# A change to a kernel

A Trainium2 kernel in raw Bass. Each change is traced through the code before it is run; then its result is given, and at the end why.

## The inputs

From the reference program:

~~~python
D_MODEL = 1024
BATCH = 1
SEQ = 256
DEPTH = 2
M_HEADS = 4
M_QK = 64
M_V = 128
M_WIDTH = M_HEADS * M_V
CONV_W = 4
A_HEADS = 8
A_HEAD_DIM = 64
A_WIDTH = A_HEADS * A_HEAD_DIM
Q_RANK = 256
KV_RANK = 128
IDX_HEADS = 8
IDX_DIM = 64
TOPK_MAX = 256
R_HEADS = 4
R_QK = 128
R_V = 128
R_WIDTH = R_HEADS * R_V
CHUNK = 128
Q_BLOCK = 128
N_BUCKETS = 32
MAX_DISTANCE = 128
ROPE_BASE = 10000.0
EPS = 1e-6
D_FF = -(((-8 * D_MODEL) // 3) // 256) * 256
IN_SPLITS = (M_HEADS * M_QK, M_HEADS * M_QK, M_WIDTH, M_HEADS, M_HEADS, M_WIDTH,
             Q_RANK, IDX_DIM, IDX_HEADS, KV_RANK,
             R_HEADS * R_QK, R_HEADS * R_QK, R_WIDTH, R_WIDTH,
             D_MODEL, D_MODEL, D_MODEL)
D_IN = sum(IN_SPLITS)
DEPTH_2 = 1
F32 = jnp.float32
PLE_DIM = 256
A_WIDTH_2 = A_HEADS * A_HEAD_DIM
MOBA_BLOCK = 256
MOBA_TOPK = 3
MOBA_QCHUNK = 16
SSD_D_INNER = D_MODEL
SSD_HEAD_DIM = 64
SSD_HEADS = SSD_D_INNER // SSD_HEAD_DIM
SSD_GROUPS = 2
SSD_D_STATE = 128
SSD_CONV = 4
def setup_inputs(seed=0):
    out = dict(first_inputs(seed))
    for name, value in second_inputs(seed + 1).items():
        if name != "x":
            out[name + "_2"] = value
    return out
def setup_inputs(seed=0):
    import zlib
    import numpy as np
    out = dict(_drawn_inputs(seed))
    spreads = {}
    factors = {'m_ibias': 64.0,
     'm_norm_g': 2.814,
     'a_kvnorm_g': 2.682,
     'd_skip_2': 9.285,
     'ssd_norm_g_2': 3.303,
     'b_rg_2': 14.205,
     'b_re_2': 19.499,
     'final_norm_g_2': 8.099,
     'conv_b_2': 2.892,
     'ffn_norm_g_2': 3.348}
    for name, (base, spread) in spreads.items():
        noise = np.random.default_rng([zlib.crc32(name.encode()), seed]).standard_normal(out[name].shape)
        drawn = base * np.exp(spread * noise) if base else spread * noise
        out[name] = jnp.asarray(drawn.astype(out[name].dtype))
    for name, factor in factors.items():
        out[name] = (out[name] * factor).astype(out[name].dtype)
    return out
~~~

## The kernel

This version passes the check below. Parts that the changes do not touch are left out, as marked.

~~~python
import math
from contextlib import ExitStack, contextmanager
import numpy as np
import concourse.bass as bass
from concourse import mybir
F32 = mybir.dt.float32
F32R = mybir.dt.float32r
ALU = mybir.AluOpType
ACT = mybir.ActivationFunctionType
AX = mybir.AxisListType
P = 128
SEQ = 256
TT = SEQ // P
D = 1024
KT = D // P
LAYERS = 2
EPS = 1e-6
QK = 2
QC = 512
RING = 3
# ... lines 21 to 30 left out
GLU = 256
# ... lines 32 to 38 left out
FRONT_Q = LAYERS * LAYER_Q + SECOND_Q
# ... lines 40 to 43 left out
DEPTH = 12
SLOT_ROWS = P * (POSITIONS + WIDE)
# ... lines 46 to 54 left out
(S_N1, S_N2, S_NS, S_CW, S_CB, S_DTB, S_AL, S_DS, S_BR, S_SW, S_END) = (
    0, 8, 16, 24, 72, 84, 100, 116, 132, 152, 152 + 8 * 36)
# ... lines 57 to 59 left out
    def up(self, k=1):
        self.n += k
        return self.reg + self.n
    def back(self, k):
        return self.reg + self.n - k
# ... lines 65 to 86 left out
WHOLE = frozenset([gate_up_at(-1, g) + j for g in range(2) for j in range(4)]
# ... lines 88 to 93 left out
SPLIT_AT = [i for i in range(MOE_Q) if i not in WHOLE]
# ... lines 95 to 114 left out
def program(nc, stream, const, small_in, x_in, onehot, relb, scratch, skewed, alibi, gains, p_in, experts, route_tab, blank, xs_rows, y_rows, out, per):
    ctx = ExitStack()
    with ctx:
# ... lines 118 to 133 left out
        hT = sb("hT", [P, 2, KT, SEQ], F32R)
        xn = sb("xn", [P, TT, D])
        bias = sb("bias", [P, HEADS_A, WIN])
        mixT = sb("mixT", [P, 3, 2, 4, SEQ], F32R)
# ... lines 138 to 141 left out
        tiny = sb("tiny", [P, 1024])
# ... lines 143 to 148 left out
        def ar(at, *shape):
            n = int(np.prod(shape))
            v = arena[:, at:at + n]
            if len(shape) == 2:
                return v.rearrange("p (a b) -> p a b", b=shape[1])
            if len(shape) == 3:
                return v.rearrange("p (a b c) -> p a b c", b=shape[1], c=shape[2])
            if len(shape) == 4:
                return v.rearrange("p (a b c d) -> p a b c d", b=shape[1], c=shape[2], d=shape[3])
            return v
# ... lines 159 to 165 left out
        K1 = 1024
# ... lines 167 to 189 left out
        bank = [ctx.enter_context(nc.psum_tensor(f"bank{i}", [P, 512], F32)) for i in range(8)]
        LIN, TR, AB = bank[0:2], bank[2:4], bank[4:8]
# ... lines 192 to 198 left out
        s_tr = sem("tr_full")
        s_th = sem("tr_hi")
        s_td = sem("tr_read")
        s_ab = sem("mix_full")
        s_ad = sem("mix_read")
# ... lines 204 to 206 left out
        s_nx = sem("normed")
        s_arg = sem("exp_arg")
# ... lines 209 to 219 left out
        s_sm = sem("small_in")
# ... lines 221 to 243 left out
        s_grow = sem("gain_row_in")
        s_scat = sem("rows_scattered")
        s_rows = sem("rows_in")
        s_ycopy = sem("outputs_copied")
        s_ystore = [sem("outputs_stored_even"), sem("outputs_stored_odd")]
# ... lines 249 to 255 stand in the diff
        qkT2 = ar(10 * K1 + 16, 2, 4, SEQ)
        v2 = ar(12 * K1 + 16, TT, 512)
        cb = ar(13 * K1 + 16, 2, WIN)
        mixT8 = mixT[:, 0:2].rearrange("p m a k t -> p (m a k t)").rearrange("p (a k t) -> p a k t", a=2, k=KT)
        bflat = bias[:].rearrange("p h w -> p (h w)")
        gain1 = gates_flat[:, 0:D]
        gain2 = bflat[:, 0:D]
        p_tok = bflat[:, D:D + 512].rearrange("p (t d) -> p t d", t=TT)
# ... lines 264 to 268 left out
        heT2 = mixT[:, 2].rearrange("p a k t -> p (a k t)")[:, 2 * QK * SEQ:4 * QK * SEQ].rearrange("p (a k t) -> p a k t", a=2, k=QK)
        h2T = logits[:].rearrange("p h w -> p (h w)")[:, D:3 * D].rearrange("p (k t) -> p k t", k=KT)
        hE = [hT, mixT8]
        xf = [v[:].rearrange("p s w -> p (s w)")[:, 0:4 * P].rearrange("p (k t) -> p k t", k=4) for v in (wexp, prob)]
        back = [raw[:, 0, :], raw[:, 1, :], raw[:, 2, :], logits[:].rearrange("p h w -> p (h w)")[:, 0:D]]
# ... lines 274 to 283 left out
        pT = wexp[:].rearrange("p s w -> p (s w)")[:, 512:512 + QK * SEQ].rearrange("p (k t) -> p k t", k=QK)
# ... lines 285 to 288 left out
        def slot(s):
            at = TT * GLU * 2 + (s % DEPTH) * QK * QC
            return arena[:, at:at + QK * QC]
        def staged(p):
            return xn[:] if tiles_of(p) == TT else xn[:, p % 2:p % 2 + 1, :]
        def tn(at, *shape):
            n = int(np.prod(shape))
            v = tiny[:, at:at + n]
            if len(shape) == 2:
                return v.rearrange("p (a b) -> p a b", b=shape[1])
            return v
        g16 = tn(64, TT, 16)
        gif = tn(96, TT, 8)
        acol, mcol = tn(176, TT, 4), tn(184, TT, 4)
# ... lines 303 to 305 left out
        dt, da, cs = tn(624, TT, 16), tn(656, TT, 16), tn(688, TT, 16)
# ... lines 307 to 319 left out
        def _(sp):
# ... lines 321 to 323 left out
            sp.dma_start(small[:], small_in[0]).then_inc(s_sm, 16)
            for i in range(1, RING):
                sp.dma_start(raw[:, i], stream[i]).then_inc(s_raw[i], 16)
            def load(r):
                for i in range(RING):
                    src = stream[r * RING + i]
                    sp.wait_ge(s_hi, r * RING + (i + 1 - RING))
                    sp.wait_ge(s_lo, r * RING + (i + 1 - RING))
                    sp.dma_start(raw[:, i], src).then_inc(s_raw[i], 16)
# ... lines 333 to 354 left out
            def expert_load(s, src):
# ... lines 356 to 361 left out
                sp.dma_start(slot(s), src).then_inc(s_slot[s % DEPTH], 16)
# ... lines 363 to 406 left out
            for t in range(TT):
                sp.wait_ge(s_x, 2 * (LAYERS + 2) + 1 + t)
# ... lines 409 to 411 left out
        def _(pe):
            lo, tr, ab = Count(s_lo), Count(s_td), Count(s_ad)
            la, ld, nx, rot = Count(s_la), Count(s_ld), Count(s_nx), Count(s_rot)
# ... lines 415 to 428 left out
            def product(lhs, nk, reader, between=None, feed=None, fed=False, each=None):
                if feed and not fed:
                    transposed(feed[0], KT // 2)
                for k0 in range(0, nk, QK):
                    if feed:
                        if k0 == QK:
                            feed[1]()
                        if 0 < k0 and k0 + QK < nk:
                            transposed(feed[0], QK, k0 + QK)
                        pe.wait_ge(s_td, tr.back(1 if k0 + QK < nk else 0))
                    hi, lw = quarter()
                    for t in range(TT):
                        if k0 == 0:
                            claim(t, reader)
                        for k in range(QK):
                            for n, (a, w) in enumerate(((0, hi), (1, hi), (0, lw))):
                                mm = pe.matmul(LIN[t][:, :], lhs[:, a, k0 + k, t * P:(t + 1) * P], w[:, k, :],
                                               start=(k0 + k == 0 and n == 0), stop=(k0 + k == nk - 1 and n == 2))
                        if t == 0 and k0 + QK == nk:
                            mm.then_inc(s_lin, 1)
                    mm.then_inc(s_used, 1)
                    if between and k0 + QK == nk // 2:
                        between()
                    if each:
                        each(k0 // QK)
            def tr_bank():
                f = tr.up()
                if tr.n > 2:
                    pe.wait_ge(s_td, f - 2)
                return TR[(tr.n - 1) % 2]
# ... lines 459 to 463 left out
            def transposed(src, nk, first=0):
                for k0 in range(first, first + nk, 2):
                    b = tr_bank()
                    for k in range(2):
                        for t in range(TT):
                            mm = pe.transpose(b[:, k * SEQ + t * P:k * SEQ + (t + 1) * P], src(t, k0 + k), ident)
                    mm.then_inc(s_tr, 1)
# ... lines 471 to 483 left out
            def layer(l):
                product(hT, KT, "act", feed=(x_cols, lambda: pe.wait_ge(s_x, xr.up())), fed=True)
# ... lines 486 to 490 left out
                def small_by_feature():
                    pe.wait_ge(s_nx, nx.up())
# ... lines 493 to 578 left out
                pe.wait_ge(s_ad, ab.back(0))
# ... lines 580 to 584 left out
                def m_by_feature():
                    pe.wait_ge(s_nx, nx.up())
                    transposed(lambda t, k: m_out[:, t, k, 0:P], 4)
                def r_by_feature():
                    pe.wait_ge(s_nx, nx.up())
# ... lines 590 to 603 left out
                pe.wait_ge(s_ad, ab.back(0))
# ... lines 605 to 626 left out
            def next_nx():
                pe.wait_ge(s_nx, nx.up())
            def y_by_feature():
                next_nx()
                transposed(y_cols, KT // 2)
            def attention(latent):
                held = []
                def turned(h):
# ... lines 635 to 637 left out
                    mm.then_inc(s_tr, 1)
# ... lines 639 to 662 left out
                def out():
# ... lines 664 to 667 left out
                    pe.wait_ge(s_ad, ab.back(0))
# ... lines 669 to 676 left out
            def seed():
                pe.wait_ge(s_ad, ab.back(0))
# ... lines 679 to 681 left out
            def hidden(later=0):
# ... lines 683 to 687 left out
                mm.then_inc(s_tr, 1)
# ... lines 689 to 723 left out
            def small_columns(n):
                pe.wait_ge(s_ad, ab.back(0))
# ... lines 726 to 730 left out
            def second():
                product(hT, KT, "act", feed=(x_cols, lambda: pe.wait_ge(s_x, xr.up())), fed=True)
                pe.wait_ge(s_nx, nx.up())
# ... lines 734 to 744 left out
                product(hT, KT, "act", between=token_tiles(0))
                product(hT, KT, "act", between=token_tiles(1))
                product(hT, KT, "act", between=token_tiles(0))
                def decay_rows():
                    pe.wait_ge(s_nx, nx.up())
                    b = tr_bank()
                    for t in range(TT):
                        mm = pe.transpose(b[0:16, t * P:(t + 1) * P], da[:, t, :], ident)
                    mm.then_inc(s_tr, 1)
                def decay_columns():
                    pe.wait_ge(s_nx, nx.up())
                    b = tr_bank()
# ... lines 757 to 759 left out
                    mm.then_inc(s_tr, 1)
                product(hT, KT, "act", between=decay_rows)
                product(hT, KT, "act", between=decay_columns)
                pe.wait_ge(s_act, acts.up(3))
                for t in range(TT):
                    for i in range(2):
                        b = tr_bank()
                        for k in range(4):
                            mm = pe.transpose(b[:, k * P:(k + 1) * P], xbcT[i][:, k, t * P:(t + 1) * P], ident)
                        mm.then_inc(s_tr, 1)
                for g in range(2):
                    scores(ab_bank(), 0, xbcT[2][:, g, :], xbcT[2][:, 2 + g, :]).then_inc(s_ab, 1)
# ... lines 772 to 778 left out
                for g in range(4):
# ... lines 780 to 784 left out
                    if g == 0:
                        pe.wait_ge(s_nx, nx.up())
                    for h in range(4 * g, 4 * g + 4):
                        pe.wait_ge(s_pp, pp.up())
                        weighted(b, P * (h % 4), 64, prob[:, h % SLOTS],
                                 lambda s: xdt[:, s, 64 * h:64 * h + 64]).then_inc(s_pv, 1)
                step, last = attention(latent=False)
# ... lines 792 to 807 stand in the diff
                free.clear()
                pe.wait_ge(s_x, xr.up())
                product(hT, KT, "act", feed=(x_cols, lambda: pe.wait_ge(s_x, xr.up())))
                product(hT, KT, "act")
            def router():
                b = ab_bank()
# ... lines 814 to 835 left out
            def gate_up(p, g, j, only=None):
                s = gate_up_at(p, g) + j
                n, split = tiles_of(p), s not in WHOLE
                if split:
# ... lines 840 to 845 left out
                for t in range(n) if only is None else (only,):
                    b = LIN[t] if n == TT else LIN[g]
                    at = slice(t * P, (t + 1) * P)
# ... lines 849 to 852 left out
                    for k in range(QK):
                        if not split:
# ... lines 855 to 862 left out
                if only != 0:
                    mm.then_inc(s_used if split else s_whole, 1)
            def hidden_turned(p, g):
                pe.wait_ge(s_made, made_before(p, g) + tiles_of(p))
                b = tr_bank()
                for k in range(QK):
                    for t in range(tiles_of(p)):
                        at = (k * tiles_of(p) + t) * P
                        mm = pe.transpose(b[:, at:at + P], he[:, t, k * P:(k + 1) * P], ident)
                mm.then_inc(s_tr, 1)
# ... lines 873 to 895 left out
            def rows_turned(p, i):
# ... lines 897 to 905 left out
                mm.then_inc(s_tr, 1)
                ready[p].append(tr.back(0))
            def last_turned():
# ... lines 909 to 912 left out
                mm.then_inc(s_tr, 1)
# ... lines 914 to 932 left out
            def experts_pe():
# ... lines 934 to 949 left out
                pe.wait_ge(s_ad, ab.back(0))
# ... lines 951 to 995 left out
        def _(act):
            hi = Count(s_hi)
            used, lin, tr, ab, raws = Count(s_used), Count(s_lin), Count(s_tr), Count(s_ab), [Count(s) for s in s_raw]
# ... lines 999 to 1003 left out
            def high():
# ... lines 1005 to 1007 left out
                src = raw[:, s, :]
                if hi.n < FRONT_Q:
                    act.wait_ge(s_raw[s], raws[s].up(16))
                else:
                    at = SPLIT_AT[hi.n - FRONT_Q]
                    act.wait_ge(s_slot[at % DEPTH], 16 * (at // DEPTH + 1))
                    src = slot(at)
# ... lines 1015 to 1017 left out
                act.activation(w_hi[:, s, :], src, ACT.Copy).then_inc(s_hi, 1)
            def unit(n, read=None, first=None, mid=None, feed=None, fed=False, early=None):
                if feed:
                    dst, gain = feed
                    if not fed:
                        split(dst, KT // 2, gain)
                    high()
                    split(dst, QK, gain, KT // 2)
                    high()
                    split(dst, QK, gain, KT // 2 + QK)
                    if early:
                        early()
                    made = 2
                else:
                    made = n // 2 if mid else 0
                    for _ in range(made):
                        high()
                    if mid:
                        mid()
                if read is None:
                    for _ in range(n - made):
                        high()
                    pos.up(n)
                    lin.up()
                    return
                for _ in range(n - 1 - made):
                    high()
                if first:
                    first()
                act.wait_ge(s_lin, lin.up())
                read(0).then_inc(s_la, 1)
                act.wait_ge(s_used, pos.up(n))
                read(1).then_inc(s_la, 1)
                high()
            def roots(n, at=0):
                act.wait_ge(s_var, var.up())
                act.activation(tiny[:, 16:16 + n], tiny[:, at:at + n], ACT.Sqrt).then_inc(s_std, 1)
            def split(dst, nk, gain=None, start=0):
                for k0 in range(start, start + nk, 2):
                    act.wait_ge(s_tr, tr.up())
                    b = TR[(tr.n - 1) % 2]
                    if gain is None:
                        act.activation(dst[:, 0, k0:k0 + 2, :].rearrange("p k t -> p (k t)"), b[:, :], ACT.Copy).then_inc(s_th, 1)
                    else:
                        for k in range(2):
                            i = act.activation(dst[:, 0, k0 + k, :], b[:, k * SEQ:(k + 1) * SEQ], ACT.Copy,
                                               scale=small[:, gain + k0 + k:gain + k0 + k + 1])
                        i.then_inc(s_th, 1)
            def exp(dst, src, scale=1.0, func=ACT.Exp):
                act.wait_ge(s_arg, arg.up())
                act.activation(dst, src, func, scale=scale).then_inc(s_exp, 1)
# ... lines 1069 to 1077 left out
            def layer(l):
# ... lines 1079 to 1090 left out
                def conv_silu():
                    act.wait_ge(s_arg, arg.up())
# ... lines 1093 to 1098 left out
                unit(4, lambda t: act.activation(mo[:, t, :], LIN[t][:, :], ACT.Sigmoid, scale=inv(t)),
                     mid=lambda: exp(tn(192, 8), tn(184, 8), -1.0))
# ... lines 1101 to 1130 left out
            def attend_latent():
# ... lines 1132 to 1134 left out
                for j in range(2):
                    act.wait_ge(s_ab, ab.up())
                    dst = mixT[:, 2, 0, 2 * j:2 * j + 2, :].rearrange("p k t -> p (k t)")
                    act.activation(dst, AB[ad.n % 4][:, :], ACT.Copy).then_inc(s_th, 1)
# ... lines 1139 to 1155 left out
            def hidden_high(dst=heT):
                act.wait_ge(s_tr, tr.up())
                act.activation(dst[:, 0].rearrange("p k t -> p (k t)"), TR[(tr.n - 1) % 2][:, :], ACT.Copy).then_inc(s_th, 1)
            xs_parts = xs_rows.rearrange("(n a p) d -> a n p d", a=4, p=P // 4)
            def feed_forward(groups, l):
                def cleared(tile, a):
                    act.dma_start(xs_parts[a][l * (groups - 2) + tile], blank[0:P // 4, :]).then_inc(s_blank, 16)
                glu(first=lambda: x_root(ACT.Silu), feed=L_N2)
                act.dma_start(small[:], small_in[l + 1]).then_inc(s_sm, 16)
                act.dma_start(gain1, gains[0]).then_inc(s_sm, 16)
                glu(halfway=hidden_high, each=lambda i: cleared(groups - 3, i))
# ... lines 1167 to 1170 left out
                for g in range(groups - 3):
                    hidden_high()
                    glu(each=lambda i: cleared(g, i))
# ... lines 1174 to 1184 left out
                act.wait_ge(s_arg, arg.up())
                split(hT, KT // 2, L_N1)
                high()
                pos.up(2)
            def second():
                act.dma_start(bflat, alibi).then_inc(s_alibi, 16)
                act.dma_start(cst[:, C_RET:C_ROUTE], route_tab).then_inc(s_rtab, 16)
                def y_blanked(i):
                    at = SLOT_ROWS - P + i * P
                    act.dma_start(y_rows[at:at + P, :], blank).then_inc(s_blank, 16)
                act.activation(sw[:, 0, :], small[:, S_SW:S_END], ACT.Copy).then_inc(s_sw, 1)
                def by_token(i):
                    return lambda t: copy(tok[i][:, t, :], t)
                def silu_conv(i):
# ... lines 1199 to 1213 stand in the diff
                    unit(4, lambda t: act.activation(xn[:, t, n * 512:(n + 1) * 512], LIN[t][:, :], ACT.Silu, scale=inv(t)),
                         mid=None if n else lambda: silu_conv(2))
                tr.up(2 * 5 + 2 + 4)
                ad.up(2 + 2 + HEADS_A)
                lv = logits[:].rearrange("p h w -> p (h w)")
                def softmax_exp():
                    exp(lv, lv)
                    act.dma_start(gain2, gains[1]).then_inc(s_sm, 16)
                    act.dma_start(p_tok, p_in.rearrange("(t p) d -> p t d", p=P)).then_inc(s_sm, 16)
                    act.dma_start(gain_row, gains[2]).then_inc(s_grow, 16)
                for g in range(4):
# ... lines 1225 to 1230 left out
                    unit(4, lambda t: act.activation(gates[:, g // 2, t, (g % 2) * 512:(g % 2 + 1) * 512], LIN[t][:, :],
                                                     ACT.Sigmoid, scale=inv(t)), mid=softmax_exp if g == 1 else None)
                tr.up(HEADS_A)
                for j in range(2):
                    act.wait_ge(s_pv, LAYERS * HEADS_A + SSD_HEADS + 4 * (j + 1))
                    dst = mixT[:, 2, 0, 2 * j:2 * j + 2, :].rearrange("p k t -> p (k t)")
                    act.activation(dst, AB[ad.n % 4][:, :], ACT.Copy).then_inc(s_th, 1)
# ... lines 1238 to 1250 stand in the diff
                for n in range(2):
                    unit(4, lambda t: act.activation(tmpg2[n][:, t, :], LIN[t][:, :], ACT.Sigmoid),
                         feed=(hT, None) if n == 0 else None)
                roots(2)
            def ahead(s):
                for _ in range(split_before(s + 1) + (3 if s in WHOLE else 2) - hi.n):
                    high()
            def router_high(first):
                for i in range(first, first + 2):
                    act.wait_ge(s_tr, tr.up())
                    b = TR[(tr.n - 1) % 2]
                    act.activation(h2T[:, 2 * i, :], b[:, 0:SEQ], ACT.Copy,
                                   scale=small[:, S_N2 + 2 * i:S_N2 + 2 * i + 1]).then_inc(s_th, 1)
            def gated(p, g):
                n, last = tiles_of(p), gate_up_at(p, g) + 3
                ahead(last)
                for t in range(n):
                    if n == TT and t == 0:
                        act.wait_ge(s_lin, lin.up())
                    elif last in WHOLE:
                        act.wait_ge(s_whole, whole_before(last + 1))
                    else:
                        act.wait_ge(s_used, split_before(last + 1))
                    b = LIN[t] if n == TT else LIN[g]
                    if p < 0:
                        i = act.activation(gbuf[:, t, :], b[:, 0:GLU], ACT.Silu, scale=inv(t))
                    else:
                        i = act.activation(gbuf[:, t, :], b[:, 0:GLU], ACT.Silu)
                    i.then_inc(s_g, 1)
            def hidden_split(p):
                act.wait_ge(s_tr, tr.up())
                n = tiles_of(p) * P
                act.activation(heT2[:, 0, :, 0:n], TR[(tr.n - 1) % 2][:, 0:QK * n].rearrange("p (k t) -> p k t", k=QK),
                               ACT.Copy).then_inc(s_th, 1)
            def rows_split(p, i):
                if p >= POSITIONS or (tiles_of(p) == 1 and i > 1):
                    return
                act.wait_ge(s_tr, tr.up())
                b = TR[(tr.n - 1) % 2]
                if tiles_of(p) == TT:
                    dst, src = hE[p % 2][:, 0, 2 * i:2 * i + 2, :], b[:, :].rearrange("p (k t) -> p k t", k=2)
                else:
                    dst, src = hE[p % 2][:, 0, 4 * i:4 * i + 2, 0:P], b[:, 0:2 * P].rearrange("p (k t) -> p k t", k=2)
                act.activation(dst, src, ACT.Copy).then_inc(s_th, 1)
            def experts_act():
# ... lines 1296 to 1310 left out
                for p in range(POSITIONS):
# ... lines 1312 to 1317 left out
                    if p == LAST_AT:
                        act.wait_ge(s_tr, tr.up())
                        act.activation(last_T, TR[(tr.n - 1) % 2][:, 0:SEQ], ACT.Copy).then_inc(s_th, 1)
# ... lines 1321 to 1327 left out
                act.wait_ge(s_tr, tr.up())
                act.activation(last_he.rearrange("p k t -> p (k t)"), TR[(tr.n - 1) % 2][:, 0:QK * P], ACT.Copy).then_inc(s_th, 1)
                for n in range(2):
                    ahead(PROJ_AT[n])
                    act.wait_ge(s_lin, lin.up())
                    act.activation(ple[:, 0, n * 512:(n + 1) * 512], LIN[0][:, :], ACT.Copy).then_inc(s_la, 1)
                    act.wait_ge(s_whole, whole_before(PROJ_AT[n] + 1))
                    act.activation(ple[:, 1, n * 512:(n + 1) * 512], LIN[1][:, :], ACT.Copy).then_inc(s_la, 1)
# ... lines 1336 to 1354 left out
            act.wait_ge(s_sm, smc.up(32))
# ... lines 1356 to 1360 left out
        def _(pool):
# ... lines 1362 to 1372 left out
            def low(q):
                i = q % RING
                src = raw[:, i, :] if q < FRONT_Q else slot(SPLIT_AT[q - FRONT_Q])
                pool.wait_ge(s_hi, q + 1)
                nc.gpsimd.tensor_tensor(w_lo[:, i, :], src, w_hi[:, i, :].bitcast(F32), ALU.subtract).then_inc(s_lo, 1)
# ... lines 1378 to 1399 left out
        def _(dve):
            lin, pos, tr, th, ab, ad, std, exps, la, ld, g, pv, xr = (
                Count(s_lin), Count(s_used), Count(s_tr), Count(s_th), Count(s_ab), Count(s_ad), Count(s_std),
                Count(s_exp), Count(s_la), Count(s_ld), Count(s_g), Count(s_pv), Count(s_x))
            smc, rs, first = Count(s_sm), Count(s_rs), Count(s_first)
# ... lines 1405 to 1407 left out
            def unit(n, read=None):
                v = lin.up()
                if read is None:
                    pos.up(n)
                    return
                dve.wait_ge(s_lin, v)
                read(0)
                dve.wait_ge(s_used, pos.up(n))
                read(1)
            def col(at, i=0):
                return small[:, at + i:at + i + 1]
            def tc(at, i=0):
                return tiny[:, at + i:at + i + 1]
            def squares(v, junk, n, i):
                return dve.tensor_tensor_reduce(junk, v, v, 1.0 / n, 0.0, ALU.mult, ALU.add, tc(0, i))
            def rstd(n, to=32, meanwhile=None):
# ... lines 1424 to 1428 left out
                last = dve.tensor_tensor(tiny[:, to:to + n], r, t, ALU.mult)
# ... lines 1430 to 1448 left out
            def split(dst, nk, gain=None, start=0):
                for k0 in range(start, start + nk, 2):
                    dve.wait_ge(s_th, th.up())
                    tr.up()
                    b = TR[(tr.n - 1) % 2]
                    for k in range(2):
                        hi = dst[:, 0, k0 + k, :].bitcast(F32)
                        bk = b[:, k * SEQ:(k + 1) * SEQ]
                        if gain is None:
                            i = dve.tensor_tensor(dst[:, 1, k0 + k, :], bk, hi, ALU.subtract)
                        else:
                            i = dve.scalar_tensor_tensor(dst[:, 1, k0 + k, :], bk, col(gain, k0 + k), hi, ALU.mult, ALU.subtract)
                    i.then_inc(s_td, 1)
            def tr_bank():
                dve.wait_ge(s_tr, tr.up())
                return TR[(tr.n - 1) % 2]
            def ab_bank():
                ad.up()
                dve.wait_ge(s_ab, ab.up())
                return AB[(ad.n - 1) % 4]
            def log1p_size(f, n, exp_at):
                a = tiny[:, exp_at[0]:exp_at[0] + n]
                dve.scalar_tensor_tensor(a, f, -1.0, f, ALU.mult, ALU.max).then_inc(s_arg, 1)
            def log1p_one_more(n, exp_at):
                e, w = (tiny[:, k:k + n] for k in exp_at[1:3])
                dve.wait_ge(s_exp, exps.up())
                dve.tensor_scalar(w, e, 1.0, None, ALU.add).then_inc(s_arg, 1)
            def log1p_rest(n, exp_at):
                a, e, w, ln, d, z = (tiny[:, k:k + n] for k in exp_at)
                dve.wait_ge(s_exp, exps.up())
                own(dve.tensor_scalar(d, w, -1.0, None, ALU.add))
                own(dve.tensor_scalar(z, d, 0.0, None, ALU.is_equal))
                own(dve.tensor_tensor(d, d, z, ALU.add))
                own(dve.reciprocal(d, d))
                own(dve.tensor_tensor(ln, ln, e, ALU.mult))
                own(dve.tensor_tensor(ln, ln, d, ALU.mult))
                own(dve.tensor_tensor(z, z, e, ALU.mult))
                own(dve.tensor_tensor(ln, ln, z, ALU.add))
# ... lines 1487 to 1529 left out
            def conv(dst, src, tiles, taps, bias_at=None, f0=0, halfway=None):
                for j in range(4):
                    for f in range(tiles):
                        s, w = src[:, f, j:j + SEQ], col(taps, 4 * (f0 + f) + j)
                        if j == 0:
                            i = dve.tensor_scalar(dst[:, f, :], s, w, None if bias_at is None else col(bias_at, f0 + f),
                                                  ALU.mult, ALU.bypass if bias_at is None else ALU.add)
                        else:
                            i = dve.scalar_tensor_tensor(dst[:, f, :], s, w, dst[:, f, :], ALU.mult, ALU.add)
                    own(i)
                    if halfway and j == 1:
                        halfway()
                dve.memset(tc(1004), 0.0).then_inc(s_arg, 1)
# ... lines 1543 to 1688 left out
            def branch(g, n, first=False, last=False):
                def read(t):
                    y, gt = xn[:, t, n * 512:(n + 1) * 512], gates[:, g, t, n * 512:(n + 1) * 512]
                    if first:
                        dve.tensor_tensor(y, LIN[t][:, :], gt, ALU.mult).then_inc(s_ld, 1)
                        ld.up()
                        return
                    dve.tensor_tensor(tmpy[:, t, :], LIN[t][:, :], gt, ALU.mult).then_inc(s_ld, 1)
                    dve.wait_ge(s_ld, ld.up())
                    i = dve.scalar_tensor_tensor(y, tmpy[:, t, :], 1.0, y, ALU.mult, ALU.add)
                    if last and t == 1:
                        i.then_inc(s_nx, 1)
                return read
# ... lines 1702 to 1755 left out
            def layer(l):
# ... lines 1757 to 1810 left out
                dve.wait_ge(s_exp, exps.up())
# ... lines 1812 to 1838 left out
            def router_low(first):
                for i in range(first, first + 2):
                    dve.wait_ge(s_th, th.up())
                    tr.up()
                    b = TR[(tr.n - 1) % 2]
                    dve.tensor_scalar(h2T[:, 2 * i + 1, :], b[:, SEQ:2 * SEQ], col(S_N2, 2 * i + 1), None, ALU.mult).then_inc(s_td, 1)
# ... lines 1845 to 1849 left out
            def choose():
# ... lines 1851 to 1871 left out
                dve.tensor_tensor(gp, lg[:, :, 0:4], pw.broadcast_to(four), ALU.subtract).then_inc(s_arg, 1)
                own(dve.memset(tiny[:, 952:960], 0.0))
                dve.tensor_tensor(ew, m2.broadcast_to(four), m1.broadcast_to(four), ALU.subtract).then_inc(s_arg, 1)
# ... lines 1875 to 1911 left out
            def weigh():
                dve.wait_ge(s_exp, exps.up(2))
# ... lines 1914 to 1934 left out
            def hidden_rest(p):
                dve.wait_ge(s_th, th.up())
# ... lines 1937 to 1940 left out
            def rows_rest(p, i):
                if p >= POSITIONS or (tiles_of(p) == 1 and i > 1):
                    return
                dve.wait_ge(s_th, th.up())
                tr.up()
                b, e = TR[(tr.n - 1) % 2], hE[p % 2]
                if tiles_of(p) == TT:
                    k, n, src = 2 * i, SEQ, b[:, :]
                else:
                    k, n, src = 4 * i, P, b[:, 0:2 * P]
# ... lines 1951 to 1978 left out
            def experts_dve():
# ... lines 1980 to 1994 left out
                for p in range(POSITIONS):
# ... lines 1996 to 2000 left out
                    if p == LAST_AT:
                        dve.wait_ge(s_th, th.up())
# ... lines 2003 to 2008 left out
                dve.wait_ge(s_th, th.up())
# ... lines 2010 to 2019 left out
                for n in range(2):
                    for t in range(TT):
                        dve.wait_ge(s_last, 2 * n + t + 1)
                        v = x[:, t, n * 512:(n + 1) * 512]
                        i = dve.tensor_tensor(v, AB[(2 * n + 2 + t) % 4][:, :], v, ALU.add)
# ... lines 2025 to 2031 stand in the diff
                    squares(x[:, t, :], xs[:, t, :], D, t)
                split(hT, QK, S_N1, KT // 2)
                for t in range(TT):
                    i = dve.tensor_tensor(xn[:, t, :], x[:, t, :], gain1, ALU.mult)
                own(i)
                split(hT, QK, S_N1, KT // 2 + QK)
# ... lines 2038 to 2040 left out
                first_inv = tn(1010, TT, 1).rearrange("p t a -> p (t a)")
# ... lines 2042 to 2052 left out
                b = ab_bank()
                f = tn(400, TT, 16)
                for t in range(TT):
                    i = dve.scalar_tensor_tensor(f[:, t, :], b[:, 16 * t:16 * t + 16], tc(X_INV, t),
                                                 small[:, S_DTB:S_DTB + 16], ALU.mult, ALU.add)
                i.then_inc(s_ad, 1)
# ... lines 2059 to 2082 stand in the diff
                    unit(4)
                    for j in range(2):
                        b = tr_bank()
                        dve.tensor_copy(qkT2[:, i, 2 * j:2 * j + 2, :].rearrange("p a t -> p (a t)"), b[:, :]).then_inc(s_td, 1)
                unit(4)
                b = tr_bank()
                dve.tensor_copy(rows2[:, 0, :], b[0:16, 0:SEQ]).then_inc(s_td, 1)
                dve.wait_ge(s_td, tr.back(0))
                dve.tensor_tensor_scan(rows2[:, 1, :], ones[:], rows2[:, 0, :], 0.0, ALU.mult, ALU.add).then_inc(s_nx, 1)
                unit(4)
                b = tr_bank()
                dve.tensor_copy(cs, b[:, 0:32].rearrange("p (t n) -> p t n", t=TT)).then_inc(s_td, 1)
                for t in range(TT):
                    for i in range(2):
                        b = tr_bank()
# ... lines 2098 to 2109 left out
                def gate_z(i):
                    dve.wait_ge(s_ad, ad.back(0))
                    cols = slice(512 * i, 512 * (i + 1))
                    own(dve.tensor_tensor(yb[:, :, cols], yb[:, :, cols], xn[:, :, cols], ALU.mult))
                    for t in range(TT):
                        j = squares(yb[:, t, cols], xn[:, t, cols], 512, 2 * t + i)
                    own(j)
                def over(v):
                    return v.unsqueeze(3).broadcast_to([P, TT, SSD_HEADS, 64])
                dve.wait_ge(s_la, la.up(2 * 8))
                for g in range(4):
# ... lines 2121 to 2128 left out
                    if g == 0:
                        skip = small[:, S_DS:S_DS + 16].unsqueeze(1).broadcast_to([P, TT, 16])
                        dve.tensor_tensor(by_head(yb), by_head(xs), over(skip), ALU.mult)
                        dve.tensor_tensor(by_head(xdt), by_head(xs), over(dt), ALU.mult).then_inc(s_nx, 1)
# ... lines 2133 to 2138 left out
                    elif g == 2:
                        dve.wait_ge(s_exp, exps.up())
# ... lines 2141 to 2147 left out
                    yv = by_head(yb)[:, :, 4 * g:4 * g + 4, :]
                    src = AB[(ad.n - 1) % 4][:, :].rearrange("p (h t d) -> p t h d", h=4, t=TT)
                    dve.tensor_tensor(yv, src, yv, ALU.add).then_inc(s_ad, 1)
# ... lines 2151 to 2153 left out
                    by_key(h)
                for j in range(2):
                    dve.wait_ge(s_th, th.up())
                    ad.up()
                    dst = mixT[:, 2, 1, 2 * j:2 * j + 2, :].rearrange("p k t -> p (k t)")
                    hi = mixT[:, 2, 0, 2 * j:2 * j + 2, :].rearrange("p k t -> p (k t)").bitcast(F32)
# ... lines 2160 to 2179 stand in the diff
                half_squares(0)
                router_low(0)
                unit(4, residual(1))
                experts_dve()
                split(hT, KT)
                dve.wait_ge(s_la, la.up(4))
# ... lines 2186 to 2193 left out
                dve.wait_ge(s_sm, smc.up(32))
# ... lines 2195 to 2205 left out
            dve.wait_ge(s_sm, smc.up(32))
            split(hT, KT // 2, L_N1)
            for l in range(LAYERS):
# ... lines 2209 to 2224 left out
def layer_stream(a, l):
    w = a["w_in"][l]
    at = np.cumsum([0, 256, 256, 512, 4, 4, 512, 256, 64, 8, 128, 512, 512, 512, 512, 1024, 1024, 1024])
# ... lines 2228 to 2236 left out
def second_stream(a):
    w = a["w_in_2"][0]
    at = np.cumsum([0, 512, 512, 512, 1024, 1536, 16, 1024, 1024])
# ... lines 2240 to 2339 left out
~~~

## The check

Each version is built for the chip and then run in the instruction-level simulator with its race detector on. The run must end, and the outputs must be finite and agree with the reference within bounds. A version can fail by a data race, a semaphore race, a deadlock, NaN or inf, wrong values, a read of memory that it has not written, or a refusal by the build. The simulator fills memory that was never written with NaN and refuses most reads of bytes that still belong to an earlier tile.

## Change 1, to the kernel above

~~~diff
--- before.py
+++ after.py
@@ -249,7 +249,6 @@
         s_back = [sem(f"rows_back{i}") for i in range(2 * TT)]
         tok = [ar(0, TT, 512), ar(K1, TT, 512)]
         yb = ar(0, TT, D)
-        conv2 = ar(2 * K1, 4, SEQ + 3)
         xbcT = [ar(3 * K1 + 16 + i * K1, 4, SEQ) for i in range(3)]
         xs = ar(6 * K1 + 16, TT, D)
         xdt = ar(8 * K1 + 16, TT, D)
@@ -792,16 +791,20 @@
                 for h in range(HEADS_A):
                     step(h)
                 last()
-                pe.wait_ge(s_ad, ab.back(0))
-                product(mixT[:, 2], 4, "dve")
-                product(mixT[:, 2], 4, "dve")
-                pe.wait_ge(s_nx, nx.up())
-                product(mixT8, KT, "dve", feed=(lambda t, k: yb[:, t, k * P:(k + 1) * P], lambda: None))
-                def y_and_p_by_feature():
-                    y_by_feature()
-                    pe.wait_ge(s_sm, 16 * (1 + 2 * LAYERS + 2))
-                    transposed(lambda t, k: p_tok[:, t, k * P:(k + 1) * P], QK)
-                product(mixT8, KT, "dve", between=y_and_p_by_feature)
+                def yb_cols(t, k):
+                    return yb[:, t, k * P:(k + 1) * P]
+                def yb_first_half():
+                    pe.wait_ge(s_nx, nx.up())
+                    transposed(yb_cols, KT // 2)
+                def p_by_feature(i):
+                    if i == 2:
+                        pe.wait_ge(s_sm, 16 * (1 + 2 * LAYERS + 2))
+                        transposed(lambda t, k: p_tok[:, t, k * P:(k + 1) * P], QK)
+                pe.wait_ge(s_ad, ab.back(1))
+                product(mixT[:, 2], 4, "dve", between=lambda: pe.wait_ge(s_ad, ab.back(0)))
+                product(mixT[:, 2], 4, "dve", between=yb_first_half)
+                product(mixT8, KT, "dve", feed=(yb_cols, next_nx), fed=True, each=p_by_feature)
+                product(mixT8, KT, "dve", between=y_by_feature)
                 product(hT, KT, "dve", feed=(y_cols, next_nx), fed=True)
                 product(hT, KT, "dve", between=x_by_feature)
                 experts_pe()
@@ -1199,15 +1202,17 @@
                     act.wait_ge(s_arg, arg.up())
                     v = xbcT[i].rearrange("p a t -> p (a t)")
                     act.activation(v, v, ACT.Silu).then_inc(s_act, 1)
-                def dt_logs():
+                def dt_exps():
                     exp(tn(464, 32), tn(432, 32), -1.0)
                     act.activation(tiny[:, 720:736], small[:, S_AL:S_AL + 16], ACT.Exp).then_inc(s_exp, 1)
+                def first_silu_and_logs():
+                    silu_conv(0)
                     exp(tn(528, 32), tn(496, 32), 1.0, ACT.Ln)
                 unit(4, by_token(0), early=lambda: roots(4), first=lambda: act.wait_ge(s_rs, rs.up()), feed=(hT, S_N1), fed=True)
-                unit(4, by_token(1), mid=dt_logs)
+                unit(4, by_token(1), mid=dt_exps)
+                unit(4, by_token(0), mid=first_silu_and_logs)
+                unit(4, by_token(1))
                 unit(4, by_token(0))
-                unit(4, by_token(1))
-                unit(4, by_token(0), mid=lambda: silu_conv(0))
                 unit(4, lambda t: copy(v2[:, t, :], t), mid=lambda: silu_conv(1))
                 for n in range(2):
                     y_blanked(n)
@@ -1238,13 +1243,11 @@
                     ad.up()
                 roots(4)
                 unit(2)
-                unit(2)
-                unit(4, feed=(mixT8, S_NS))
-                def y_and_p():
-                    split(hT, KT // 2)
-                    act.wait_ge(s_tr, tr.up())
-                    act.activation(pT[:, 0, :], TR[(tr.n - 1) % 2][:, 0:SEQ], ACT.Copy).then_inc(s_th, 1)
-                unit(4, mid=y_and_p)
+                unit(2, mid=lambda: split(mixT8, KT // 2, S_NS))
+                unit(4, feed=(mixT8, S_NS), fed=True)
+                act.wait_ge(s_tr, tr.up())
+                act.activation(pT[:, 0, :], TR[(tr.n - 1) % 2][:, 0:SEQ], ACT.Copy).then_inc(s_th, 1)
+                unit(4, mid=lambda: split(hT, KT // 2))
                 unit(4, feed=(hT, None), fed=True)
                 unit(4, mid=lambda: router_high(0))
                 experts_act()
@@ -2025,7 +2028,6 @@
                     i.then_inc(s_x, 1)
                 dve.wait_ge(s_x, xr.up(2))
             def second():
-                dve.memset(conv2[:, :, 0:3], 0.0)
                 dve.wait_ge(s_sw, 1)
                 dve.tensor_tensor(sw[:, 1, :], small[:, S_SW:S_END], sw[:, 0, :].bitcast(F32), ALU.subtract).then_inc(s_nx, 1)
                 for t in range(TT):
@@ -2059,24 +2061,34 @@
                 dve.wait_ge(s_ad, ad.back(0))
                 dt_at = (432, 464, 496, 528, 560, 592)
                 log1p_size(tiny[:, 400:432], 32, dt_at)
-                log1p_one_more(32, dt_at)
-                exps.up()
-                log1p_rest(32, dt_at)
-                own(dve.tensor_scalar(f, f, 0.0, None, ALU.max))
-                own(dve.tensor_tensor(dt, f, tn(528, TT, 16), ALU.add))
-                own(dve.tensor_scalar(tiny[:, 720:736], tiny[:, 720:736], -1.0, None, ALU.mult))
-                dve.tensor_tensor(da, dt, tiny[:, 720:736].unsqueeze(1).broadcast_to([P, TT, 16]), ALU.mult).then_inc(s_nx, 1)
+                def step_sizes():
+                    exps.up()
+                    log1p_rest(32, dt_at)
+                    own(dve.tensor_scalar(f, f, 0.0, None, ALU.max))
+                    own(dve.tensor_tensor(dt, f, tn(528, TT, 16), ALU.add))
+                    own(dve.tensor_scalar(tiny[:, 720:736], tiny[:, 720:736], -1.0, None, ALU.mult))
+                    dve.tensor_tensor(da, dt, tiny[:, 720:736].unsqueeze(1).broadcast_to([P, TT, 16]), ALU.mult).then_inc(s_nx, 1)
                 def conv_chunk(c):
                     for j in range(2):
-                        b = tr_bank()
-                        dve.tensor_copy(conv2[:, 2 * j:2 * j + 2, 3:SEQ + 3],
-                                        b[:, :].rearrange("p (a t) -> p a t", a=2)).then_inc(s_td, 1)
-                    dve.wait_ge(s_td, tr.back(0))
-                    conv(xbcT[c], conv2, 4, S_CW, S_CB, 4 * c)
+                        src = tr_bank()[:, :].rearrange("p (a t) -> p a t", a=2)
+                        for late in range(4):
+                            for f in range(2):
+                                at = 4 * c + 2 * j + f
+                                dst, w = xbcT[c][:, 2 * j + f, late:SEQ], col(S_CW, 4 * at + 3 - late)
+                                if late == 0:
+                                    i = dve.tensor_scalar(dst, src[:, f, :], w, col(S_CB, at), ALU.mult, ALU.add)
+                                else:
+                                    i = dve.scalar_tensor_tensor(dst, src[:, f, 0:SEQ - late], w, dst, ALU.mult, ALU.add)
+                            if late < 3:
+                                own(i)
+                        i.then_inc(s_td, 1)
+                    dve.memset(tc(1004), 0.0).then_inc(s_arg, 1)
                 unit(4)
                 conv_chunk(0)
+                log1p_one_more(32, dt_at)
                 unit(4)
                 conv_chunk(1)
+                step_sizes()
                 unit(4)
                 conv_chunk(2)
                 for i in range(2):
@@ -2160,20 +2172,27 @@
                     dve.tensor_tensor(dst, AB[(ad.n - 1) % 4][:, :], hi, ALU.subtract).then_inc(s_ad, 1)
                 gate_z(1)
                 rstd(4)
-                for t in range(TT):
-                    for g in range(2):
-                        v = yb[:, t, g * 512:(g + 1) * 512]
-                        i = dve.tensor_scalar(v, v, tc(32, 2 * t + g), None, ALU.mult)
-                i.then_inc(s_nx, 1)
                 dve.wait_ge(s_la, la.up(2 * 4))
-                unit(2, branch(0, 0, first=True))
+                def yb_scaled(t, g):
+                    v = yb[:, t, g * 512:(g + 1) * 512]
+                    return dve.tensor_scalar(v, v, tc(32, 2 * t + g), None, ALU.mult)
+                gated = branch(0, 0, first=True)
+                def gated_and_scaled(t):
+                    gated(t)
+                    i = yb_scaled(t, 0)
+                    if t == 1:
+                        i.then_inc(s_nx, 1)
+                unit(2, gated_and_scaled)
+                yb_scaled(0, 1)
+                yb_scaled(1, 1).then_inc(s_nx, 1)
+                split(mixT8, KT // 2, S_NS)
                 unit(2, branch(0, 1, first=True))
-                split(mixT8, KT, S_NS)
+                split(mixT8, KT // 2, S_NS, KT // 2)
                 unit(4, branch(1, 0, last=True))
-                split(hT, KT // 2)
                 dve.wait_ge(s_th, th.up())
                 tr.up()
                 dve.tensor_copy(pT[:, 1, :], TR[(tr.n - 1) % 2][:, SEQ:2 * SEQ]).then_inc(s_td, 1)
+                split(hT, KT // 2)
                 unit(4, branch(1, 1, last=True))
                 split(hT, KT // 2, None, KT // 2)
                 unit(4, residual(0))
~~~

### Trace

1. The diff, hunk by hunk.
   - Buffer list: `conv2` (arena from 2*K1) is dropped.
   - PE tail of `second()`: the s_ad wait is split in two; the yb transposes start in the second mixT[:, 2] product; the p_tok transposes move into the third product through `each`; y's first half moves to the fourth product's `between`. Touches TR banks, s_td, s_nx, s_sm.
   - ACT front: exps, first Silu and Ln are rearranged over the units (s_arg, s_exp, s_act).
   - ACT tail: mixT8's first split moves to the second unit; the pT copy now follows the third unit.
   - DVE `second()` start: the conv2 memset is removed.
   - DVE front: `step_sizes` is deferred, and `conv_chunk` reads PSUM directly into xbcT.
   - DVE tail: yb scaling is interleaved with branch(0, 0), mixT8's split is halved, and the pT copy comes before hT's split.

2. conv2. Is a reader left? The printed copy and `conv` call that used it are both replaced; the causal padding is now done by `late:SEQ` and `0:SEQ - late`. For late=3, dst columns 3..255 take src 0..252 with tap index 3-3=0, which matches the old j=0 tap at offset 0. For late=0 all 256 columns are written with tap 3 plus bias before any read of dst. Values agree.

3. conv_chunk ordering. Each late step 0, 1, 2 ends in `own(i)`, on which the next step's read of dst depends (own's body is left out). After late=3, `i.then_inc(s_td, 1)` frees the bank once its last reader ends. For j=1 the dst tiles are 2 and 3, separate from j=0's. Each instruction has one PSUM tensor input, within the PSUM page's limit of one in the Trainium skill. The s_arg signal sits on a later memset on the same engine. The Vector page describes a flush before the next op starts, but also says that flush is no visibility fence for a read on that engine. Nothing printed decides how the detector treats this last write, so it remains a small risk.

4. s_arg and s_exp counts. DVE increments s_arg in the order log1p_size (1), conv0 (2), one_more (3), conv1 (4), conv2 chunk (5), relative to the section. ACT waits in the order `dt_exps` (1), `silu_conv(0)` (2), Ln (3), silu 1 (4), silu 2 (5). They match. s_exp: exp 1, the A_log exp 2, Ln 3; DVE's one_more takes 1, `exps.up()` in step_sizes takes 2, and log1p_rest waits for 3. They match.

5. Does the front form a cycle? The visible PE products are p1 (fed), then `token_tiles(0)`, `(1)`, `(0)`, decay_rows, decay_columns, making p2 to p6. Chunk 0's transposes occur in the middle of p2; conv0 and one_more follow without Ln; ACT's Silu and Ln in p3's mid need those two. step_sizes comes after conv1, whose transposes come in p3, and decay_rows waits for its s_nx in p5. No cycle appears there.

6. PE tail, first two products. `product(mixT[:, 2], 4, ...)` has k0 = 0 and 2; `between` fires after k0=0 because 0+2 == 4//2. The first quarter uses k tiles 0 and 1, written with the first s_ad, and back(1) covers it; back(0) is met before tiles 2 and 3. In the second product `yb_first_half` runs after k0=0: it waits s_nx for `gated_and_scaled` at t=1, which comes after product 1, then fills two TR banks. Both t of columns 0..511 are scaled by then. This closes.

7. Third product, nk=8, fed=True. Call the PE's s_td count T after yb_first_half's two banks.
   - k0=0: no transposes; wait back(1) = T-1.
   - k0=2: `next_nx` (met by `yb_scaled(1, 1).then_inc(s_nx, 1)`); `transposed(feed[0], QK, 4)` makes the count T+1; wait back(1) = T.
   - k0=4: transposes from 6, count T+2; wait back(1) = T+1. After this quarter, `each(k0 // QK)` is each(2).
   - In `p_by_feature`, i == 2: wait s_sm, then `transposed(..., QK)`: one bank, count T+3.
   - k0=6: no transposes; `pe.wait_ge(s_td, tr.back(1 if k0 + QK < nk else 0))` is back(0) = T+3.
   So the last quarter waits not only for yb's bank T+2 but also for p's bank T+3.

8. Who posts T+3? The DVE tail, in order: `split(mixT8, KT // 2, S_NS)` posts up to T; `unit(2, branch(0, 1, first=True))` uses product 2; `split(mixT8, KT // 2, S_NS, KT // 2)` posts T+1 and T+2; then `unit(4, branch(1, 0, last=True))`; only after that come `dve.wait_ge(s_th, th.up())` and the pT copy with `.then_inc(s_td, 1)`, which is T+3.

9. What does that unit wait for? DVE `unit` does `dve.wait_ge(s_lin, v)` with v the third product of this tail. In `product` s_lin is posted by `if t == 0 and k0 + QK == nk: mm.then_inc(s_lin, 1)`, that is, in the k0=6 quarter. The PE reaches that quarter only past s_td >= T+3. So the PE waits for the DVE's pT copy, and the DVE, before that copy, waits for a PE matmul behind that wait.

10. Could another engine post it? ACT's third unit `unit(4, feed=(mixT8, S_NS), fed=True)` has read None, so it does not wait for s_lin; ACT copies pT[:, 0] and posts s_th, not s_td. In the printed lines s_td increments are DVE's. Could a spare s_td increment exist? T+3 counts one PE bank per DVE post: splits and copies each post once per tr_bank, so there is no slack. In the old order p's transposes sat in the fourth product, which had no feed and so no such `back(0)` wait on s_td, and the DVE copied pT after product 3; this is why it did not lock before.

11. The remaining places. ACT's split of mixT8 in the second unit's mid needs PE's transposes after product 2's first quarter, and made=1 high has issued by then. In the fourth product `y_by_feature` waits s_nx from branch(1, 0) and has no cycle of its own. The pT order on DVE, p before y, agrees with PE's bank order.

12. Weighing. The unfenced last conv write in step 3 is at most a possible earlier fault, and its signal does sit on a later instruction of the same engine. The cycle of steps 7 to 9 holds on every schedule: PE at k0=6 of the third product needs T+3, DVE needs that product's s_lin first. The forecast is a deadlock in the tail of the second block.

Verdict before the run: it deadlocks (chance of passing: 3 in 100).

### Result

The version deadlocked.

~~~text
DeadlockException: Deadlock detected!
simulate(): machine quiescent with 23 timeline(s) still parked — deadlock:
  core 0 I-11853: parked on SemWait { wait: SyncWait { sync_type: semaphore, id: 105, ant_name: Some("quarter_used"), wait_mode: sem_ge_imm, wait_value: Some(344), wait_reg: None }, receive_overhead_ns: 8 }
  core 0 I-12620: parked on SemWait { wait: SyncWait { sync_type: semaphore, id: 103, ant_name: Some("hi_done"), wait_mode: sem_ge_reg, wait_value: None, wait_reg: Some("Pool_tmp_12617") }, receive_overhead_ns: 35 }
  core 0 I-14676: parked on SemWait { wait: SyncWait { sync_type: semaphore, id: 106, ant_name: Some("lin_full"), wait_mode: sem_ge_imm, wait_value: Some(85), wait_reg: None }, receive_overhead_ns: 7 }
[cut]
~~~

## Trying a fix

Steps 7 to 9 found this cycle. `lin_full` at 85 is likely the DVE's wait for the third tail product, and `quarter_used` at 344 likely ACT's for that product's last quarter. The p transposes must follow that quarter, so `each` has to act at 3.

~~~diff
--- before.py
+++ after.py
@@ -798,5 +798,5 @@
                     transposed(yb_cols, KT // 2)
                 def p_by_feature(i):
-                    if i == 2:
+                    if i == 3:
                         pe.wait_ge(s_sm, 16 * (1 + 2 * LAYERS + 2))
                         transposed(lambda t, k: p_tok[:, t, k * P:(k + 1) * P], QK)
~~~

The last quarter now waits only for T+2, which the DVE posts before it waits on `s_lin`. The p bank still precedes y's banks on PE, ACT and DVE, so every count stays. ACT's pT copy now waits until after that quarter, whose high parts it has already issued. The fourth product gets its last high part after the copy. The main risk is a fault further on, not reached before; it weighs little. Chance of passing: 90 in 100.

The patched version passed the check.

The check passes with `if i == 3:`, so the cycle is gone and no second fault shows; the patched version was not run on a chip. It cures the fault without an added wait. It moves p's transposes from before the third product's last quarter to after it, still ahead of the fourth product. Tying `quarter_used` and `lin_full` to engines and quarters was a guess that rests on left-out lines.

## Why change 1 failed

The rule comes from the code: in a fed product the last quarter waits with `tr.back(0)` for the newest TR bank, whoever had it filled. A bank added before that wait must be emptied by work that needs no signal which the PE posts only after the wait, such as this product's `s_lin`. Before the change p's bank was filled in the fourth product, which had no feed and so no such wait. A chip would be harmed too: the Trainium skill's page on debugging hangs lists unsatisfiable semaphore waits as a cause.

The trace in hindsight. The forecast of a deadlock was right, and steps 7 to 9 decided it. Step 10 rightly excludes ACT as the engine that posts T+3: its pT copy posts s_th.

Two side remarks are false, and neither touches the verdict. Step 1 says that y's first half moves to the fourth product's `between`, but `y_and_p_by_feature` already ran `y_by_feature` there, and only p's transposes left it. Step 5 numbers the printed products p2 to p6, but the DVE empties five token rounds before the decay rows (three for `conv_chunk`, two for `qkT2`) and ACT counts them in `tr.up(2 * 5 + 2 + 4)`. The printed PE lines show only three of these rounds, so two stand in the left-out lines and `decay_rows` falls in p7, not p5, which leaves step 5's finding of no cycle as it was.

Steps 3 and 5 rest partly on left-out lines: the body of `own`, and the part of `second()` between its first and later products. The doubt in step 3, the last conv write before its s_arg memset, stands unchanged in the patched version, so the checker does not object to it; on a chip it was not run. The front part of the change in steps 2 to 5 passes there as well.

To carry over. When transposes are inserted between the quarters of a fed product, recount what each later wait on `s_td` now includes, the `back(0)` wait above all. Then check that whoever empties the added bank does not first wait for a signal that the PE posts only behind such a wait, such as that product's `s_lin`.
